# Two-layer trunk of gated RWKV, SSM, retention and LRU branches

A Trainium2 kernel in Tile, and a series of changes to it. Each change is traced through the code, then its result is given.

Each layer normalises the stream, runs four branches over 528 tokens, gates and merges them, and adds a feed-forward block. Weights arrive as `raw` tiles that `blocks8` splits into `hi` and `lo`; `dense` sums three products of them in PSUM banks of the `psd` pool. The RWKV branch takes eight head pairs in nine chunks of 64 tokens: `rwkv_front` scales the operands by the decays, `rwkv_inverse` builds the chunk matrices and inverts them in blocks, and `rwkv_back` carries the state through `SU` and `S` with the two-slot `psr` pool. TensorE multiplies, VectorE and ScalarE evacuate PSUM, and GpSimd and the DMA queues do fills, copies and spills. The kernel writes no semaphore of its own: waits come from tracked tile accesses, and `soon` and `group` only shape the scheduler's order.

## The inputs

The reference program's inputs, by name, type and shape:

~~~text
x: float32 [1, 512, 1024]
meta: float32 [16, 1024]
norm_mix: float32 [2, 1024]
norm_ffn: float32 [2, 1024]
w_in: float32 [2, 1024, 15632]
rwkv_mu: float32 [2, 3328]
rwkv_w2: float32 [2, 64, 1024]
rwkv_a2: float32 [2, 64, 1024]
rwkv_g2: float32 [2, 128, 1024]
rwkv_vec: float32 [2, 6, 1024]
rwkv_rk: float32 [2, 16, 64]
rwkv_v0: float32 [1, 1024]
rwkv_v1: float32 [1, 1024, 32]
rwkv_v2: float32 [1, 32, 1024]
ssm_conv_w: float32 [2, 4, 2048]
ssm_conv_b: float32 [2, 2048]
ssm_dt_bias: float32 [2, 16]
ssm_a_log: float32 [2, 16]
ssm_d: float32 [2, 16]
ssm_norm: float32 [2, 1024]
lru_conv_w: float32 [2, 4, 1024]
lru_conv_b: float32 [2, 1024]
lru_w_gate: float32 [2, 2, 8, 128, 128]
lru_b_gate: float32 [2, 2, 1024]
lru_lambda: float32 [2, 1024]
w_branch: float32 [2, 4, 1024, 1024]
w_out: float32 [2, 1024, 1024]
w_ffn_in: float32 [2, 1024, 5632]
w_ffn_out: float32 [2, 2816, 1024]
final_norm: float32 [1024]
~~~

## The kernel

This version passes the check below. Parts that the changes do not touch are left out, as marked.

~~~python
import math
from contextlib import ExitStack
import numpy as np
import concourse.bacc as bacc
import concourse.bass as bass
import concourse.tile as tile
from concourse import mybir
from concourse.bass_utils import run_bass_kernel_spmd
F32 = mybir.dt.float32
F32R = mybir.dt.float32r
AF = mybir.ActivationFunctionType
ALU = mybir.AluOpType
PSUM = bass.MemoryType.PSUM
MUL, ADD, SUB, MIN, MAX = ALU.mult, ALU.add, ALU.subtract, ALU.min, ALU.max
DEPTH = 2
D = 1024
NT = 8
T = 528
H2 = 264
META = 16
FH = 2816
NF = FH // 128
C64 = 9
PAD = 48
TP = T + PAD
CL = 88
NC = 6
RWKV0, SSM0, RET0, LRU0, GATE0 = 0, 3328, 6416, 9488, 11536
PCOLS = [
    ("nmix", 8), ("nffn", 8), ("fnorm", 8), ("mu", 26), ("w0", 8), ("a0", 8), ("kk", 8), ("ka", 8),
    ("lnw", 8), ("lnb", 8), ("rk", 8), ("v0", 8), ("scw", 64), ("scb", 16), ("snorm", 8), ("dsk", 8),
    ("lcw", 32), ("lcb", 8), ("lbg", 16), ("lam", 8), ("dtb", 1), ("alog", 1),
]
POFF, NPAR = {}, 0
for _n, _c in PCOLS:
    POFF[_n] = NPAR
    NPAR += _c
CCOLS = [("ident", 128), ("ones", 128), ("hb", 128), ("cent", 128), ("tri", 128), ("cau", 88),
         ("qdec", 4 * 88), ("kdec", 4 * 88), ("cdec", 4), ("cos", T), ("sin", T)]
COFF, NCST = {}, 0
for _n, _c in CCOLS:
    COFF[_n] = NCST
    NCST += _c
SOON, SOONW = 250, 300
DENSE = 5.4
OTHERS = 8 * (2 * DENSE + 2.6) + DENSE + 4 * (6 * DENSE + 10.4) + 4 * (6 * DENSE + 14.3)
F1, F2, F3 = 48.0, 33.0, 170.0
UV = 2
GK = 2, 3, 3
NCST0 = COFF["qdec"]
def _constants():
    c = np.zeros((128, NCST), np.float32)
    def put(name, a):
        a = np.asarray(a)
        c[: a.shape[0], COFF[name]:COFF[name] + a.shape[1]] = a
    i = np.arange(128)
    blk = (i[:, None] // 64 == i[None, :] // 64).astype(np.float64)
    put("ident", np.eye(128))
    put("ones", np.ones((128, 128)))
    put("hb", blk)
    put("cent", np.eye(128) - blk / 64.0)
    li = i % 64
    strict = (li[:, None] < li[None, :64]).astype(np.float64)
    incl = (li[:, None] <= li[None, :64]).astype(np.float64)
    put("tri", np.concatenate([strict, incl], axis=1))
    j = np.arange(CL)
    put("cau", 1.0 * (j[:, None] <= j[None, :]))
    lg = np.log1p(-np.exp2(-5.0 - np.repeat(np.arange(8), 64))).reshape(4, 128)
    put("qdec", np.exp((j + 1.0) * lg[:, :, None]).transpose(1, 0, 2).reshape(128, 4 * CL))
    put("kdec", 0.125 * np.exp(-(j + 1.0) * lg[:, :, None]).transpose(1, 0, 2).reshape(128, 4 * CL))
    put("cdec", np.exp(CL * lg).T)
    f = np.power(10000.0, -np.arange(32) / 32.0)
    ang = f[:, None] * np.arange(T)[None, :]
    put("cos", np.tile(np.cos(ang), (4, 1)))
    put("sin", np.tile(np.concatenate([-np.sin(ang), np.sin(ang)]), (2, 1)))
    return c
class _Em:
    def __init__(self, ctx, tc, io):
        self.ctx, self.tc, self.nc, self.io = ctx, tc, tc.nc, io
        self.reqs = []
        self.raws, self.nraw = [], 0
        self.wq = None
        self.dq = 0
    def pool(self, name, bufs, space=None, stack=None, side=None):
        kw = {} if space is None else {"space": space}
        if side:
            kw["side"] = side
        return (stack or self.ctx).enter_context(
            self.tc.tile_pool(name=name, bufs=bufs, reuse_waits="tile", **kw))
    def t(self, pool, cols, tag, bufs=None, dt=F32, parts=128):
        shape = [parts] + (list(cols) if isinstance(cols, (list, tuple)) else [cols])
        kw = {} if bufs is None else {"bufs": bufs}
        return pool.tile(shape, dt, tag=tag, name=tag, **kw)
    def soon(self, n=SOON):
        return self.tc.high_priority(offset=n)
    def setup(self):
        nc = self.nc
        self.cp = self.pool("const", 1)
        self.hp = self.pool("hn", 8)
        self.wp = self.pool("wts", 2)
        self.psd = self.pool("psd", 2, PSUM)
        self.psr = self.pool("psr", 2, PSUM)
        self.psm = self.pool("psm", 2, PSUM)
        self.cst = self.t(self.cp, NCST0, "cst")
        nc.gpsimd.dma_start(out=self.cst, in_=self.io["cst"][:, :NCST0])
        self.kb = self.t(self.cp, 8, "kb")
        vals = [1e-6, 64e-5, 1e-5, math.log(0.5), math.log(0.25), 1.0]
        self.bias = {}
        for i, v in enumerate(vals):
            nc.vector.memset(self.kb[:, i:i + 1], v)
            self.bias[v] = self.kb[:, i:i + 1]
    def c(self, name, rows=slice(0, 128)):
        w = dict(CCOLS)[name]
        return self.cst[rows, COFF[name]:COFF[name] + w]
    def par(self, name, j=0, n=1, rows=slice(0, 128)):
        o = POFF[name] + j
        return self.pt[rows, o:o + n]
    def load_params(self, l):
        self.pt = self.t(self.cp, NPAR, "par")
        self.nc.sync.dma_start(out=self.pt, in_=self.io["par"][l])
    def derive_params(self):
# ... lines 122 to 128 left out
        dv = self.t(self.cp, o, "pard")
        self.der = lambda name, j=0, n=1, rows=slice(0, 128): dv[rows, off[name] + j:off[name] + j + n]
        def ts(out, in_, a, b):
            nc.vector.tensor_scalar(out=out, in0=in_, scalar1=a, scalar2=b, op0=MUL, op1=ADD)
# ... lines 133 to 156 left out
        nc.scalar.activation(u, u, AF.Ln)
        z = self.t(pool, n, tag + "z", bufs=1, parts=parts)
        nc.vector.tensor_scalar(out=z, in0=d, scalar1=0.0, scalar2=None, op0=ALU.is_equal)
        nc.vector.tensor_tensor(out=u, in0=u, in1=z, op=ADD)
        nc.vector.tensor_tensor(out=d, in0=d, in1=z, op=ADD)
        nc.vector.reciprocal(out=d, in_=d)
        nc.vector.tensor_tensor(out=u, in0=u, in1=d, op=MUL)
        nc.vector.tensor_tensor(out=u, in0=u, in1=e, op=MUL)
        nc.vector.scalar_tensor_tensor(out=u, in0=x, scalar=0.0, in1=u, op0=MAX, op1=ADD)
        return u
    def load_raw(self):
        raw = self.t(self.wp, [8, 128], "raw", bufs=3)
        self.nc.sync.dma_start(out=raw, in_=self.io["w"][self.nraw])
        self.nraw += 1
        self.raws.append(raw)
    def blocks8(self, reqs):
        nc = self.nc
        if not self.raws:
            self.load_raw()
        raw = self.raws.pop(0)
        self.reqs.extend(reqs + [None] * (8 - len(reqs)))
        hi = self.t(self.wp, [8, 128], "whi", bufs=3, dt=F32R)
        lo = self.t(self.wp, [8, 128], "wlo", bufs=3, dt=F32R)
        n = len(reqs)
        with self.soon(SOONW):
            nc.scalar.activation(hi[:, :n], raw[:, :n], AF.Copy)
            nc.vector.tensor_tensor(out=lo[:, :n], in0=raw[:, :n], in1=hi[:, :n].bitcast(F32), op=SUB)
        return hi, lo
    def wide(self, n=T):
        ps = self.t(self.psd, [2, 512], "d")
        return ps[:, :, :H2] if n == T else ps[:, 0:1, :n]
    def bank(self, pool):
        return self.t(pool, 512, "s")
    def dense(self, src, c0, X, nk=8, tok=0, n=T, ncol=128):
        nc = self.nc
        name, idx = src
        ps = self.wide(n)
        for k0 in range(0, nk, 8):
            ks = range(k0, min(nk, k0 + 8))
            hi, lo = self.blocks8([(name, idx, k * 128, c0, ncol) for k in ks])
            for k in ks:
                for w, xi in ((hi, 0), (hi, 1), (lo, 0)):
                    xv = v2(X[k][xi][:, tok:tok + n])
                    for h in range(xv.shape[1]):
                        nc.tensor.matmul(ps[:, h], w[:, k - k0], xv[:, h],
                                         start=(k == 0 and w is hi and xi == 0), stop=(k == nk - 1 and w is lo))
        return ps
    def dense_half(self, ws, X, nk, ts):
        ps = self.t(self.psd, [2, 512], "d")[:, 0, :ts.stop - ts.start]
        for k in range(nk):
            hi, lo = ws[k // 8]
            for w, xi in ((hi, 0), (hi, 1), (lo, 0)):
                self.nc.tensor.matmul(ps, w[:, k % 8], X[k][xi][:, ts],
                                      start=(k == 0 and w is hi and xi == 0), stop=(k == nk - 1 and w is lo))
        return ps
    def split(self, x, hpool, htag, ltag, bufs=None, n=T):
        nc = self.nc
        hi = self.t(hpool, T, htag, bufs=bufs, dt=F32R)[:, :n]
        lo = self.t(hpool, T, ltag, bufs=bufs, dt=F32R)[:, :n]
        nc.scalar.activation(hi, x, AF.Copy)
        nc.vector.tensor_tensor(out=lo, in0=x, in1=hi.bitcast(F32), op=SUB)
        return hi, lo
    def halves(self, pool, pairs, use, rows=128):
        n = pairs[0][1].shape[-1]
        w = H2 if n == T else n
        for o in range(0, n, w):
            ps = self.bank(pool)[:rows, :w]
            for i, (lhsT, rhs) in enumerate(pairs):
                self.nc.tensor.matmul(ps, lhsT, rhs[:, o:o + w], start=(i == 0), stop=(i == len(pairs) - 1))
            with self.soon():
                use(ps, slice(o, o + w))
    def norm_begin(self, wname, n):
        self.nw, self.nn, self.nacc = wname, n, None
        self.U = []
    def norm_add(self, j, s, split=True, eng=None):
        nc = self.nc
        eng = eng or nc.vector
        n = self.nn
        if split:
            hi = self.t(self.hp, T, "hh", dt=F32R)[:, :n]
            lo = self.t(self.hp, T, "hl", dt=F32R)[:, :n]
            nc.scalar.activation(hi, s, AF.Copy, scale=self.par(self.nw, j))
            nc.vector.scalar_tensor_tensor(out=lo, in0=s, scalar=self.par(self.nw, j), in1=hi.bitcast(F32),
                                           op0=MUL, op1=SUB)
            self.U.append((hi, lo))
        sq = self.t(self.np, T, "nsq", bufs=3)[:, :n]
        nc.scalar.activation(sq, s, AF.Square)
# ... lines 244 to 246 left out
    def norm_end(self):
        r = self.nr = self.t(self.np, T, "nr")[:, :self.nn]
        with self.soon():
            self.halves(self.psm, [(self.c("ones"), self.nacc)], lambda ps, ts: self.nc.scalar.activation(
                r[:, ts], ps, AF.Ln, bias=self.bias[1e-6], scale=1.0 / D))
            self.nc.scalar.activation(r, r, AF.Exp, scale=-0.5)
    def normed(self, j, s):
        y = self.t(self.np, T, "nhn", bufs=2)[:, :self.nn]
        self.nc.vector.scalar_tensor_tensor(out=y, in0=s, scalar=self.par(self.nw, j), in1=self.nr, op0=MUL, op1=MUL)
        return y
    def conv(self, ps, p, tag, wcol, stride, bcol, j, bufs=None):
        nc = self.nc
        xc = self.t(p, T + 3, tag, bufs=bufs)
        nc.gpsimd.memset(xc[:, T:T + 3], 0.0)
        with self.soon():
            nc.scalar.activation(v2(xc[:, :T]), ps, AF.Identity, bias=self.par(bcol, j),
                                 scale=self.par(wcol, 3 * stride + j))
            for d in (1, 2, 3):
                nc.vector.scalar_tensor_tensor(out=v2(xc[:, d:d + T]), in0=ps,
                                               scalar=self.par(wcol, (3 - d) * stride + j),
                                               in1=v2(xc[:, d:d + T]), op0=MUL, op1=ADD)
        return xc[:, :T]
    def lru(self, l, j, X, p, out):
# ... lines 270 to 276 left out
        g1 = self.t(p, T, "g1")
        with self.soon():
            nc.scalar.activation(v2(g1), ps, AF.Square)
            nc.vector.tensor_copy(v2(yi), ps)
        yield DENSE
        ths = []
        for g in range(2):
            th = self.t(p, T, f"th{g}")
            self.halves(self.psm, [(gw[:, g], xc)], lambda ps, ts: nc.scalar.activation(
                th[:, ts], ps, AF.Tanh, bias=self.der("hlbg", g * 8 + j), scale=0.5))
            ths.append(th)
# ... lines 288 to 308 left out
    def ret_consts(self, p):
        n = NCST - NCST0
        self.rc = self.t(p, n, "rc", bufs=1)
        self.nc.gpsimd.dma_start(out=self.rc, in_=self.io["cst"][:, NCST0:])
    def rcc(self, name, rows=slice(0, 128)):
        o, w = COFF[name] - NCST0, dict(CCOLS)[name]
        return self.rc[rows, o:o + w]
    def rope(self, ps, p, tag, dec, j):
        nc = self.nc
        x = self.t(p, T, "rx", bufs=1)
        xs = self.t(p, T, "rxs", bufs=1)
        with self.soon():
            nc.scalar.activation(v2(x), ps, AF.Copy)
        for b in range(4):
            o = (b ^ 1) * 32
# ... lines 324 to 328 left out
        nc.vector.tensor_tensor(
            out=r.rearrange("p (c x) -> p c x", c=NC), in0=x.rearrange("p (c x) -> p c x", c=NC),
            in1=self.rcc(dec)[:, j * CL:(j + 1) * CL].unsqueeze(1).broadcast_to([128, NC, CL]), op=MUL)
        return r
    def transposes(self, src, use):
        nc = self.nc
        k = src.shape[0]
        for a in range(2):
            ps = self.bank(self.psm)[:CL, :3 * k]
            for c in range(3):
                o = (3 * a + c) * CL
                nc.tensor.transpose(ps[:, c * k:c * k + k], src[:, o:o + CL], self.c("ident")[:k, :k])
            with self.soon():
                use(ps, a)
    def ret(self, l, j, X, p, out):
# ... lines 344 to 366 left out
        def halfview(t, a):
            return t[:, 3 * a:3 * a + 3].rearrange("p c x -> p (c x)")
# ... lines 369 to 389 left out
        R = self.t(p, [NC, 128], "R")
# ... lines 391 to 426 left out
    def group(self, fs, after=False):
        for i, f in enumerate(fs):
            ins = f()
            ins = getattr(ins, "ins", ins)
            if i or after:
                self.tc.add_manual_dep(
                    ins, self.glast.name,
                    mybir.DependencyInfo(mybir.DependencyClass.NoSync, mybir.DependencyReason.DATA),
                    reason="accumulation groups of one bank")
            self.glast = ins
    def ssm_common(self, l, X):
        with ExitStack() as st:
            yield from self._ssm_common(l, X, self.pool("dt", 1, stack=st), self.cp)
# ... lines 440 to 478 left out
    def ssm_xbc(self, l, m, X, p, tag):
        nc = self.nc
        ps = self.dense(("w_in", l), SSM0 + 1024 + m * 128, X)
        xc = self.conv(ps, p, tag, "scw", 16, "scb", m)
        th = self.t(p, T, "M", bufs=3)
        nc.scalar.activation(th, xc, AF.Tanh, scale=0.5)
        nc.vector.scalar_tensor_tensor(out=xc, in0=th, scalar=1.0, in1=xc, op0=ADD, op1=MUL)
        return xc
    def ssm(self, l, g, X, p, out):
# ... lines 488 to 516 left out
        BT = self.t(p, [NC, 128], "BT", parts=CL)
# ... lines 518 to 527 left out
        S = self.t(p, [NC, 256], "S")
# ... lines 529 to 545 left out
        for e in range(2):
# ... lines 547 to 549 left out
            for i in range(2):
                acb = self.t(p, T, "acb")
                nc.gpsimd.dma_start(out=acb, in_=self.acd[h0 + i:h0 + i + 1].broadcast_to([128, T]))
                M = self.t(p, T, "M", bufs=3, parts=CL)
# ... lines 554 to 587 left out
        rs = self.t(p, T, "M", bufs=3)
        self.halves(self.psm, sqs, lambda ps, ts: nc.scalar.activation(
            rs[:, ts], ps, AF.Ln, bias=self.bias[1e-5], scale=1.0 / 1024))
        nc.scalar.activation(rs, rs, AF.Exp, bias=self.bias[math.log(0.5)], scale=-0.5)
# ... lines 592 to 596 left out
    def shift(self, ps, p, tag, muj, pad, bufs=None):
        nc = self.nc
        r = self.r
        if r is not None:
            y = self.t(self.np, T, "nhn", bufs=2)
            with self.soon():
                nc.vector.tensor_tensor(out=v2(y), in0=ps, in1=v2(r), op=MUL)
            ps = v2(y)
# ... lines 605 to 607 left out
        nc.gpsimd.memset(x[:, pad + T:], 0.0)
        with self.soon():
            nc.scalar.activation(v2(x[:, pad:pad + T]), ps, AF.Copy, scale=self.der("omu", muj))
            nc.vector.scalar_tensor_tensor(out=v2(x[:, pad + 1:pad + 1 + T]), in0=ps, scalar=self.par("mu", muj),
                                           in1=v2(x[:, pad + 1:pad + 1 + T]), op0=MUL, op1=ADD)
        return x[:, :pad + T]
    def rwkv_common(self, l, S, p):
# ... lines 615 to 617 left out
        nc.gpsimd.memset(self.m576, 1.0)
        nc.gpsimd.memset(self.m576.rearrange("p (c x) -> p c x", c=C64)[:, :, 0:1], 0.0)
        self.X, self.r = self.U, self.nr
        self.wdad = self.shift(self.dense(src, RWKV0 + 3072, self.X), p, "wdad", 24, 0, bufs=1)
# ... lines 622 to 625 left out
        def normed():
            self.X = [self.split(self.normed(j, S[j]), self.hp, "hh", "hl") for j in range(NT)]
            self.r = None
# ... lines 629 to 636 left out
        for j in range(NT):
# ... lines 638 to 641 left out
            for h in range(2):
                nc.tensor.matmul(acc[h], v1[:, j], v[:, PAD + h * H2:PAD + (h + 1) * H2], start=(j == 0),
                                 stop=(j == NT - 1))
        self.t32 = self.t(p, T, "t32", bufs=1, parts=32)
        for h in range(2):
            nc.scalar.activation(self.t32[:, h * H2:(h + 1) * H2], acc[h], AF.Copy)
    def rwkv_front(self, l, j, p, q):
        nc = self.nc
        m = self.psm
        src = ("w_in", l)
        V = slice(PAD, TP)
# ... lines 653 to 661 left out
        lv = lam[:, V]
        self.halves(m, [(sw[0:64, 0], self.wdad[0:64])], lambda ps, ts: nc.scalar.activation(
            lv[:, ts], ps, AF.Tanh, bias=self.der("hw0", j), scale=0.5))
        al = 0.5 * math.exp(-0.5)
# ... lines 666 to 668 left out
        E = self.t(q, [C64, 65], "E")
        nc.gpsimd.memset(E[:, :, 0:1], 1.0)
        ech3 = ech.rearrange("p (c x) -> p c x", c=C64)
        nc.scalar.activation(E[:, :, 1:], ech3, AF.Exp, scale=-1.0)
        Pc = self.t(q, C64, "Pc", bufs=2)
        nc.gpsimd.tensor_copy(Pc, E[:, :, 64])
        nc.scalar.activation(ech, ech, AF.Exp, bias=self.bias[math.log(0.5)])
        tha = self.t(p, T, "tha")
        self.halves(m, [(sw[64:128, 0], self.wdad[64:128])], lambda ps, ts: nc.scalar.activation(
            tha[:, ts], ps, AF.Tanh, bias=self.der("na0", j), scale=-0.5))
        kk = self.t(p, TP, "kkn")
        nc.scalar.activation(kk, k, AF.Copy, scale=self.par("kk", j))
        tmp = self.t(p, T, "rtmp")
        nc.scalar.activation(tmp, kk[:, V], AF.Square)
        n2 = self.t(p, TP + 1, "r")[:, :T]
        self.halves(m, [(self.c("hb"), tmp)], lambda ps, ts: nc.vector.tensor_scalar(
            out=n2[:, ts], in0=ps, scalar1=1e-24, scalar2=None, op0=MAX))
        nc.scalar.activation(tmp, n2, AF.Ln)
# ... lines 687 to 694 left out
        AR = self.t(q, [C64, 3, 64], "AR", bufs=2)
        bk = self.t(q, [C64, 3, 64], "bk")
        def c3(x):
            return x.rearrange("p (c x) -> p c x", c=C64)
        lo, hi = slice(0, 64), slice(64, 128)
        for rows, s in ((lo, 0), (hi, 2)):
            nc.vector.tensor_tensor(out=AR[rows, :, s], in0=c3(kk)[rows], in1=E[rows, :, :64], op=MUL)
            nc.vector.tensor_tensor(out=bk[rows, :, s], in0=c3(b2)[rows], in1=ech3[rows], op=MUL)
        nc.vector.tensor_tensor(out=bk[:, :, 1], in0=c3(k), in1=ech3, op=MUL)
        r = self.shift(self.dense(src, RWKV0 + j * 128, self.X), p, "r", j, PAD)
        nc.vector.tensor_tensor(out=AR[:, :, 1], in0=c3(r), in1=E[:, :, 1:], op=MUL)
        nc.vector.scalar_tensor_tensor(out=tmp, in0=r[:, V], scalar=self.par("rk", j), in1=k[:, V], op0=MUL, op1=MUL)
        if l == 0:
            v = self.shift(self.dense(src, RWKV0 + 2048 + j * 128, self.X), p, "v", 16 + j, PAD)
            nc.gpsimd.dma_start(out=self.vfd[j], in_=v[:, V])
        else:
            v = self.t(p, TP + 1, "v")[:, :TP]
            nc.gpsimd.memset(v[:, :PAD], 0.0)
# ... lines 713 to 715 left out
            thv = tha
            self.halves(m, [(sw[0:32, 1], self.t32)], lambda ps, ts: nc.scalar.activation(
                thv[:, ts], ps, AF.Tanh, bias=self.der("hv0", j), scale=0.5))
            nc.vector.tensor_tensor(out=vd, in0=vd, in1=v[:, V], op=SUB)
# ... lines 720 to 722 left out
        vv = v[:, V]
        self.halves(m, [(self.c("hb"), tmp)], lambda ps, ts: nc.vector.scalar_tensor_tensor(
            out=bv[:, ts], in0=ps, scalar=0.5, in1=vv[:, ts], op0=MUL, op1=MUL))
        return g2, AR, bk, Pc, v, bv
    def rwkv_inverse(self, l, j, fr, p, q):
        nc = self.nc
        g2, AR, bk, P, v, bv = fr
        lo, hi = slice(0, 64), slice(64, 128)
        Xm = self.t(q, [C64, 64], "Xm")
        MR = self.t(q, [C64, 2, 64], "MR")
        strict = self.c("tri")[:, :64].unsqueeze(1)
        incl = self.c("tri")[:, 64:].unsqueeze(1)
        blocks = [slice(b, b + 32) for b in range(0, 128, 32)]
        for c0 in range(0, C64, 3):
            cs = slice(c0, c0 + 3)
            for own, opp, h in ((lo, hi, 0), (hi, lo, 1)):
                ps = self.bank(self.psr)[:, :384].rearrange("p (c s x) -> p c s x", c=3, s=2)
                for c in range(c0, c0 + 3):
                    nc.tensor.matmul(ps[:, c - c0], bk[own, c, h:h + 2].rearrange("p s x -> p (s x)"),
                                     AR[own, c, h:h + 2], start=True, stop=True)
                b0, b1 = blocks[2 * h:2 * h + 2]
                nc.vector.tensor_tensor(out=Xm[b1, cs, :32], in0=ps[b1, :, h, 32:],
                                        in1=strict[b1, :, 32:].broadcast_to([32, 3, 32]), op=MUL)
                nc.vector.tensor_tensor(out=Xm[b0, cs], in0=ps[b0, :, h], in1=strict[b0].broadcast_to([32, 3, 64]),
                                        op=MUL)
                nc.vector.tensor_tensor(out=MR[:, cs, h], in0=ps[:, :, 1 - h], in1=incl.broadcast_to([128, 3, 64]),
                                        op=MUL)
                nc.vector.tensor_tensor(out=AR[opp, cs, 2 * h], in0=ps[opp, :, h],
                                        in1=strict[opp].broadcast_to([64, 3, 64]), op=MUL)
        BK = self.t(q, [C64, 2, 64], "BK")
        for c0, n in ((0, 5), (5, 4)):
            for rows, h in ((lo, 0), (hi, 1)):
                ps = self.bank(self.psr).rearrange("p (c x) -> p c x", c=8)
                for c in range(c0, c0 + n):
                    nc.tensor.transpose(ps[:, c - c0], bk[rows, c, h:h + 2].rearrange("p s x -> p (s x)"),
                                        self.c("ident", rows)[:, rows])
                nc.scalar.activation(BK[:, c0:c0 + n, h], ps[:, :n], AF.Copy)
        SU = self.t(q, [C64, 2, 64], "SU")
        nc.gpsimd.memset(SU[lo, 0, 0], 0.0)
        nc.gpsimd.memset(SU[hi, 0, 1], 0.0)
        for c0 in range(0, C64, 8):
            n = min(8, C64 - c0)
            ps = self.bank(self.psr).rearrange("p (c x) -> p c x", c=8)
            for c in range(c0, c0 + n):
                for rows, opp in ((lo, hi), (hi, lo)):
                    nc.tensor.matmul(ps[opp, c - c0], v[rows, c * 64:c * 64 + 64], self.c("cent", rows)[:, rows],
                                     start=True, stop=True)
            nc.scalar.activation(SU[hi, c0:c0 + n, 0], ps[hi, :n], AF.Copy)
            nc.scalar.activation(SU[lo, c0:c0 + n, 1], ps[lo, :n], AF.Copy)
        i = self.ninv
        self.ninv += 1
        xd = self.tc.dram_tile([C64, 128, 32], F32, name=f"xd{i}")
        nd = self.tc.dram_tile([C64, 128, 32], F32, name=f"nd{i}")
        nc.gpsimd.dma_start(out=xd.rearrange("c r t -> r c t"), in_=Xm[:, :, :32])
        nl = 4 * C64
        Xl = self.t(q, 1056, "Xl", parts=nl)
        Nl = self.t(q, 2 * TP, "NS", parts=nl)
# ... lines 780 to 783 left out
        for a in range(31, 0, -1):
            w = 32 - a
            pr = self.t(q, 288, "sm", bufs=2, parts=nl)[:, :a * w].rearrange("p (i t) -> p i t", i=a)
            nc.vector.tensor_tensor(out=pr, in0=X3[:, :a, a:a + 1].broadcast_to([nl, a, w]),
                                    in1=N3[:, a:a + 1, a:].broadcast_to([nl, a, w]), op=MUL)
            nc.vector.tensor_tensor(out=N3[:, :a, a:], in0=N3[:, :a, a:], in1=pr, op=ADD)
        nc.gpsimd.dma_start(out=nd.rearrange("c (g i) t -> (c g) (i t)", g=4), in_=Nl[:, :1024])
        NS = self.t(q, 2 * TP, "NS").rearrange("p (a c x) -> p a c x", a=2, c=C64)
        for h in range(2):
            b0, b1 = blocks[2 * h:2 * h + 2]
            nc.gpsimd.memset(NS[b1, 0, :, :32], 0.0)
            nc.gpsimd.dma_start(out=NS[b0, 0, :, :32], in_=nd[:, b0].rearrange("c r t -> r c t"))
            nc.gpsimd.dma_start(out=NS[b1, 0, :, 32:], in_=nd[:, b1].rearrange("c r t -> r c t"))
        return Xm, MR, BK, SU, NS
    def rwkv_back(self, l, j, fr, iv, p, q):
        nc = self.nc
        g2, AR, bk, P, v, bv = fr
        Xm, MR, BK, SU, NS = iv
        lo, hi = slice(0, 64), slice(64, 128)
        blocks = [slice(b, b + 32) for b in range(0, 128, 32)]
        N, S = NS[:, 0], NS[:, 1]
        NTr, G1 = (self.t(q, [C64, 32], "sm", bufs=2) for _ in range(2))
        nc.vector.transpose(NTr, N[:, :, :32])
        def bank():
            return self.bank(self.psr)[:, :C64 * 32].rearrange("p (c x) -> p c x", c=C64)
        ps = bank()
        for h in range(2):
            b0, b1 = blocks[2 * h:2 * h + 2]
            for c in range(C64):
                nc.tensor.matmul(ps[b1, c], Xm[b0, c, 32:], NTr[b0, c], start=True, stop=True)
            nc.vector.tensor_copy(G1[b1], ps[b1])
        ps = bank()
        for h in range(2):
            b0, b1 = blocks[2 * h:2 * h + 2]
            for c in range(C64):
                nc.tensor.matmul(ps[b0, c], G1[b1, c], N[b1, c, 32:], start=True, stop=True)
            nc.vector.tensor_copy(N[b0, :, 32:], ps[b0])
        nc.gpsimd.memset(S[:, 0], 0.0)
        halves = ((lo, 0, 0), (hi, 1, 2))
        for c in range(C64):
            ps = self.bank(self.psr)[:, :64]
            self.group([lambda rows=rows, h=h, s=s: nc.tensor.matmul(
                ps[rows], AR[:, c, s], SU[:, c, h], start=True, stop=True) for rows, h, s in halves[::-1]])
            G = self.t(q, 64, "G", bufs=2)
            with self.soon():
                nc.vector.tensor_copy(G, ps)
            ps = self.bank(self.psr)[:, :64]
            for rows, h, s in halves:
                nc.tensor.matmul(ps[rows], N[rows, c], G[rows], start=True, stop=True)
            with self.soon():
                nc.vector.tensor_copy(SU[lo, c, 0], ps[lo])
                nc.vector.tensor_copy(SU[hi, c, 1], ps[hi])
            if c == C64 - 1:
                break
            Pc = P[:, c:c + 1]
            if c:
                PS_ = self.t(q, 64, "PS_", bufs=2)
                nc.gpsimd.tensor_scalar(out=PS_, in0=S[:, c], scalar1=Pc, scalar2=None, op0=MUL)
            ps = self.bank(self.psr)[:, :64]
            self.group([lambda rows=rows, h=h, s=s: nc.tensor.matmul(
                ps[rows], BK[:, c, h], SU[:, c, h], start=True, stop=True) for rows, h, s in halves[::-1]])
            for rows, h in ((lo, 0), (hi, 1)):
                with self.soon():
                    if c:
                        nc.vector.scalar_tensor_tensor(out=SU[rows, c + 1, h], in0=ps[rows], scalar=Pc[rows],
                                                       in1=PS_[rows], op0=MUL, op1=ADD)
                    else:
                        nc.vector.tensor_scalar(out=SU[rows, c + 1, h], in0=ps[rows], scalar1=Pc[rows], scalar2=None,
                                                op0=MUL)
                nc.gpsimd.tensor_copy(S[rows, c + 1], SU[rows, c + 1, h])
        y = self.t(p, T, "wy")
        y2 = self.t(p, T, "wy2")
        for c0, c1 in ((0, 8), (8, 9)):
            ps = self.bank(self.psr)
            for rows, h, s in halves:
                for c in range(c0, c1):
                    o = ps[rows, (c - c0) * 64:(c - c0) * 64 + 64]
                    fs = [lambda: nc.tensor.matmul(o, SU[:, c, h], MR[:, c, h], start=(c == 0), stop=True)]
                    if c:
                        fs.insert(0, lambda: nc.tensor.matmul(o, S[rows, c], AR[rows, c, 1], start=True, stop=False))
                    self.group(fs, after=c > c0)
            a = max(c0 * 64, PAD)
            src = ps[:, a - c0 * 64:(c1 - c0) * 64]
            nc.vector.tensor_copy(y[:, a - PAD:c1 * 64 - PAD], src)
            nc.scalar.activation(y2[:, a - PAD:c1 * 64 - PAD], src, AF.Square)
        return y, y2, bv, g2
    def rwkv_finish(self, j, back):
        nc = self.nc
        y, y2, bv, g2 = back
        self.halves(self.psr, [(self.c("hb"), y2)], lambda ps, ts: nc.scalar.activation(
            y2[:, ts], ps, AF.Ln, bias=self.bias[64e-5], scale=1.0 / 64))
        nc.scalar.activation(y2, y2, AF.Exp, scale=-0.5)
        nc.vector.tensor_tensor(out=y, in0=y, in1=y2, op=MUL)
        nc.vector.scalar_tensor_tensor(out=y, in0=y, scalar=self.par("lnw", j), in1=bv, op0=MUL, op1=ADD)
        self.halves(self.psr, [(g2, self.sg)], lambda ps, ts: nc.vector.scalar_tensor_tensor(
            out=y[:, ts], in0=y[:, ts], scalar=self.par("lnb", j), in1=ps, op0=ADD, op1=MUL))
        return y
    def spill(self, name, j, y):
        d = self.tc.dram_tile([128, y.shape[-1]], F32, name=f"{name}{self.l}_{j}")
        self.nc.gpsimd.dma_start(out=d, in_=y)
        return d
    def gate(self, l, b, m, X, tp, tok, n):
        nc = self.nc
        pg = self.dense(("w_in", l), GATE0 + b * D + m * 128, X, tok=tok, n=n)
        th = self.t(tp, T, "gth")[:, :n]
        with self.soon():
            nc.scalar.activation(v2(th), pg, AF.Tanh, scale=0.5)
            return self.spill(f"g{b}", m, th)
    def branch(self, l, b, Yd, Gd, X, M, tp, yp, tok, n):
        nc = self.nc
        Y = []
# ... lines 895 to 898 left out
        for m in range(NT):
            th = self.t(tp, T, "gth")[:, :n]
            if Gd[m] is not None:
                nc.gpsimd.dma_start(out=th, in_=Gd[m])
            else:
                pg = self.dense(("w_in", l), GATE0 + b * D + m * 128, X, tok=tok, n=n)
                nc.scalar.activation(v2(th), pg, AF.Tanh, scale=0.5)
            pz = self.dense(("w_branch", (l, b)), m * 128, Y, n=n)
            if M[m] is None:
                M[m] = self.t(self.ap, T, "acc")[:, :n]
                nc.vector.scalar_tensor_tensor(out=v2(M[m]), in0=v2(th), scalar=1.0, in1=pz, op0=ADD, op1=MUL)
            else:
                nc.vector.scalar_tensor_tensor(out=v2(th), in0=v2(th), scalar=1.0, in1=pz, op0=ADD, op1=MUL)
                nc.vector.tensor_tensor(out=M[m], in0=M[m], in1=th, op=ADD)
# ... lines 913 to 915 left out
        def gate(k):
            for _ in range(k):
                b, m = next(gates, (None, None))
                if b is not None:
                    G[b][m] = self.gate(l, b, m, X, tg, tok, n)
                    yield DENSE
        def pool(name):
            self.st2.close()
            self.st2 = ExitStack()
            self.p2 = self.pool(name, 1, stack=self.st2)
# ... lines 926 to 941 left out
    def layer(self, l, S, sst, sd):
        nc = self.nc
        self.l = l
        last = l == DEPTH - 1
        tok = META if last else 0
        n = T - tok
        YA, YB, YC, YD = [], [], [], []
        G = [[None] * NT for _ in range(4)]
        with ExitStack() as st:
# ... lines 951 to 954 left out
            X = self.X
# ... lines 956 to 961 left out
            def fill():
                nonlocal left
                goal = left * (1 - slots[0] / sum(slots)) if slots else -1e9
                del slots[:1]
                while left > goal:
                    c = next(work, None)
                    if c is None:
                        break
                    left -= c
            for j in range(NT):
                iv = self.rwkv_inverse(l, j, fr, p, q)
                fill()
                bk = self.rwkv_back(l, j, fr, iv, p, q)
                YA.append(self.spill("ya", j, self.rwkv_finish(j, bk)))
                if j + 1 < NT:
                    fr = self.rwkv_front(l, j + 1, p, q)
# ... lines 978 to 981 left out
        M = [None] * NT
# ... lines 983 to 992 left out
        MX = [self.split(M[m], self.hp, "hh", "hl", n=n) for m in range(NT)]
# ... lines 994 to 996 left out
        with ExitStack() as st:
            p = self.pool("res", 3, stack=st)
            self.norm_begin("nffn", n)
            for m in range(NT):
# ... lines 1001 to 1003 left out
                o = self.t(self.sp, T, "acc")[:, :n]
                with self.soon():
                    nc.vector.scalar_tensor_tensor(out=v2(o), in0=ps, scalar=0.5, in1=v2(s), op0=MUL, op1=ADD)
                S2.append(o)
# ... lines 1008 to 1073 left out
    def stream(self):
        sst = ExitStack()
        self.sp = self.pool("s", 8, stack=sst)
        self.np = self.pool("norm", 1, stack=sst)
        return sst
    def trunk(self):
# ... lines 1080 to 1082 left out
        S = []
# ... lines 1084 to 1102 left out
def v2(ap):
    return ap.rearrange("p (h t) -> p h t", h=2 if ap.shape[-1] == T else 1)
NBLK = DEPTH * (122 * 8 + 8 + 256 + 64 + 44 * 8 + 24 * 8)
def _params(a):
    par = np.zeros((DEPTH, 128, NPAR), np.float32)
    def put(l, name, v):
        v = v.reshape(-1, 128).T
        par[l, :, POFF[name]:POFF[name] + v.shape[1]] = v
# ... lines 1111 to 1131 left out
def _pack(a, reqs):
    w = np.zeros((NBLK // 8, 128, 8, 128), np.float32)
    for i, r in enumerate(reqs):
        if r is not None:
            name, idx, k0, c0, n = r
            w[i // 8, :, i % 8, :n] = a[name][idx][k0:k0 + 128, c0:c0 + n]
    return w
def kernel(**inputs):
# ... lines 1140 to 1155 left out
    io = {k: nc.dram_tensor(k, v.shape, F32, kind="ExternalInput").ap() for k, v in arrays.items()}
    io["w"] = nc.dram_tensor("w", (NBLK // 8, 128, 8, 128), F32, kind="ExternalInput").ap()
    io["out"] = nc.dram_tensor("out", (NT, 128, T - META), F32, kind="ExternalOutput").ap()
# ... lines 1159 to 1168 left out
~~~

## The check

Each version is built for the chip and then run in the instruction-level simulator with its race detector on. The run must end, and the outputs must be finite and agree with the reference within bounds. A version can fail by a data race (a PSUM bank conflict among them), a semaphore race, a deadlock, NaN or inf, wrong values, a read of memory that it has not written, or a refusal by the build. The simulator fills memory that was never written with NaN and refuses most reads of bytes that still belong to an earlier tile. Tile gives a tile its slot at its first write; tiles of one tag take their slots in the order in which the code first writes them, while other ready work may be reordered; a deadlock over slots is found when the kernel is built.

## Change 1, to the kernel above

~~~diff
--- before.py
+++ after.py
@@ -840,16 +840,15 @@
                 PS_ = self.t(q, 64, "PS_", bufs=2)
                 nc.gpsimd.tensor_scalar(out=PS_, in0=S[:, c], scalar1=Pc, scalar2=None, op0=MUL)
             ps = self.bank(self.psr)[:, :64]
-            self.group([lambda rows=rows, h=h, s=s: nc.tensor.matmul(
-                ps[rows], BK[:, c, h], SU[:, c, h], start=True, stop=True) for rows, h, s in halves[::-1]])
+            for rows, h, s in halves:
+                nc.tensor.matmul(ps[rows], BK[:, c, h], SU[:, c, h], start=True, stop=True)
             for rows, h in ((lo, 0), (hi, 1)):
-                with self.soon():
-                    if c:
-                        nc.vector.scalar_tensor_tensor(out=SU[rows, c + 1, h], in0=ps[rows], scalar=Pc[rows],
-                                                       in1=PS_[rows], op0=MUL, op1=ADD)
-                    else:
-                        nc.vector.tensor_scalar(out=SU[rows, c + 1, h], in0=ps[rows], scalar1=Pc[rows], scalar2=None,
-                                                op0=MUL)
+                if c:
+                    nc.vector.scalar_tensor_tensor(out=SU[rows, c + 1, h], in0=ps[rows], scalar=Pc[rows],
+                                                   in1=PS_[rows], op0=MUL, op1=ADD)
+                else:
+                    nc.vector.tensor_scalar(out=SU[rows, c + 1, h], in0=ps[rows], scalar1=Pc[rows], scalar2=None,
+                                            op0=MUL)
                 nc.gpsimd.tensor_copy(S[rows, c + 1], SU[rows, c + 1, h])
         y = self.t(p, T, "wy")
         y2 = self.t(p, T, "wy2")
~~~

The change issues the two BK matmuls of the state update in a plain loop, without self.group, and writes SU[rows, c + 1, h] at ordinary priority. Two things are to be checked: whether the two start=True matmuls into halves of one ps bank are independent of each other's order, and whether the psr and PS_ slots are still released in an order that lets the build finish.

The loop issues `BK[:, c, 0]` with `SU[:, c, 0]` into `ps[lo]` and `BK[:, c, 1]` with `SU[:, c, 1]` into `ps[hi]`. Each contracts 128 partitions and writes 64: quadrants 0 and 1, then 2 and 3. A start clears written bits per bank and written quadrant, and each product is finished by its single matmul, so neither touches a sum of the other. The update for `lo` reads `ps[lo]`, the one for `hi` reads `ps[hi]`, and both still compute `ps` times `Pc`, plus `PS_` after chunk 0.

The BK bank takes the `psr` slot of the chunk's AR bank, released by the copy to `G`. The next AR bank takes the N bank's slot, released by the copies into `SU`; the next N bank takes the BK bank's slot, released by the two updates. `PS_` has two slots: chunk c waits for the updates of chunk c - 2. `PS_` reads `S[:, c]`, copied in chunk c - 1. All of these lines precede their waiters in the code, so ordinary priority changes timing and leaves no slot waiting on later work.

Verdict: it passes the check.

Result: the version passed the check.

## Change 2, to the kernel above

~~~diff
--- before.py
+++ after.py
@@ -817,7 +817,7 @@
             b0, b1 = blocks[2 * h:2 * h + 2]
             for c in range(C64):
                 nc.tensor.matmul(ps[b0, c], G1[b1, c], N[b1, c, 32:], start=True, stop=True)
-            nc.vector.tensor_copy(N[b0, :, 32:], ps[b0])
+            nc.scalar.activation(N[b0, :, 32:], ps[b0], AF.Copy)
         nc.gpsimd.memset(S[:, 0], 0.0)
         halves = ((lo, 0, 0), (hi, 1, 2))
         for c in range(C64):
~~~

The change moves the copy of ps[b0] into N[b0, :, 32:] from VectorE to ScalarE, as an AF.Copy activation. Two things are to be checked: whether ScalarE's read of ps for one h is kept apart from TensorE's writes to the same bank and quadrant, and whether N[b0, :, 32:] is complete before the matmuls of the chunk loop read N[rows, c].

For h = 0 nine matmuls write `ps[b0]` at partitions 0-31, quadrant 0; for h = 1 nine write partitions 64-95, quadrant 2. The activation for one h reads only the quadrant that its own nine matmuls filled, and it waits for them as a tracked read after write. While ScalarE reads quadrant 0, the only other writes to this tile go to quadrant 2. The Trainium skill, page "PSUM — Partial Sum Buffer", states that different quadrants of one bank may be accessed together, and the scheduler besides keeps accesses of one tensor's bank apart. Source and destination are fp32 and 32 by 9 by 32, so the copy carries the same values.

`N[rows, c]` has four blocks per half. The left block of `b0` and the right block of `b1` come by DMA from `nd`, the left block of `b1` is a `memset` to 0.0, and the right block of `b0` is this activation. It writes `b0`, while the matmuls before it read `N[b1, c, 32:]`, other partitions. The chunk loop's matmuls read `N[rows, c]` and so wait for ScalarE's completion through the tracked dependency.

Verdict: it passes the check.

Result: the version passed the check.

## Change 3, on top of change 1

~~~diff
--- before.py
+++ after.py
@@ -41,7 +41,7 @@
 for _n, _c in CCOLS:
     COFF[_n] = NCST
     NCST += _c
-SOON, SOONW = 250, 300
+SOON = 1000
 DENSE = 5.4
 OTHERS = 8 * (2 * DENSE + 2.6) + DENSE + 4 * (6 * DENSE + 10.4) + 4 * (6 * DENSE + 14.3)
 F1, F2, F3 = 48.0, 33.0, 170.0
@@ -91,8 +91,8 @@
         shape = [parts] + (list(cols) if isinstance(cols, (list, tuple)) else [cols])
         kw = {} if bufs is None else {"bufs": bufs}
         return pool.tile(shape, dt, tag=tag, name=tag, **kw)
-    def soon(self, n=SOON):
-        return self.tc.high_priority(offset=n)
+    def soon(self):
+        return self.tc.high_priority(offset=SOON)
     def setup(self):
         nc = self.nc
         self.cp = self.pool("const", 1)
@@ -178,7 +178,7 @@
         hi = self.t(self.wp, [8, 128], "whi", bufs=3, dt=F32R)
         lo = self.t(self.wp, [8, 128], "wlo", bufs=3, dt=F32R)
         n = len(reqs)
-        with self.soon(SOONW):
+        with self.soon():
             nc.scalar.activation(hi[:, :n], raw[:, :n], AF.Copy)
             nc.vector.tensor_tensor(out=lo[:, :n], in0=raw[:, :n], in1=hi[:, :n].bitcast(F32), op=SUB)
         return hi, lo
@@ -749,6 +749,9 @@
                                         op=MUL)
                 nc.vector.tensor_tensor(out=AR[opp, cs, 2 * h], in0=ps[opp, :, h],
                                         in1=strict[opp].broadcast_to([64, 3, 64]), op=MUL)
+        for rows, h in ((lo, 0), (hi, 1)):
+            b = bk[rows, :, h:h + 2].rearrange("p c s x -> p c (s x)")
+            nc.gpsimd.tensor_tensor(out=b, in0=b, in1=P[rows].unsqueeze(2).broadcast_to([64, C64, 128]), op=MUL)
         BK = self.t(q, [C64, 2, 64], "BK")
         for c0, n in ((0, 5), (5, 4)):
             for rows, h in ((lo, 0), (hi, 1)):
@@ -822,33 +825,26 @@
         halves = ((lo, 0, 0), (hi, 1, 2))
         for c in range(C64):
             ps = self.bank(self.psr)[:, :64]
-            self.group([lambda rows=rows, h=h, s=s: nc.tensor.matmul(
-                ps[rows], AR[:, c, s], SU[:, c, h], start=True, stop=True) for rows, h, s in halves[::-1]])
+            self.group([lambda rows=rows, h=h, s=s: nc.tensor.matmul(ps[rows], AR[:, c, s], SU[:, c, h], start=True, stop=True)
+                        for rows, h, s in halves[::-1]])
             G = self.t(q, 64, "G", bufs=2)
-            with self.soon():
-                nc.vector.tensor_copy(G, ps)
+            nc.vector.tensor_copy(G, ps)
             ps = self.bank(self.psr)[:, :64]
             for rows, h, s in halves:
                 nc.tensor.matmul(ps[rows], N[rows, c], G[rows], start=True, stop=True)
-            with self.soon():
-                nc.vector.tensor_copy(SU[lo, c, 0], ps[lo])
-                nc.vector.tensor_copy(SU[hi, c, 1], ps[hi])
+            nc.vector.tensor_copy(SU[lo, c, 0], ps[lo])
+            nc.vector.tensor_copy(SU[hi, c, 1], ps[hi])
             if c == C64 - 1:
                 break
-            Pc = P[:, c:c + 1]
-            if c:
-                PS_ = self.t(q, 64, "PS_", bufs=2)
-                nc.gpsimd.tensor_scalar(out=PS_, in0=S[:, c], scalar1=Pc, scalar2=None, op0=MUL)
             ps = self.bank(self.psr)[:, :64]
-            for rows, h, s in halves:
-                nc.tensor.matmul(ps[rows], BK[:, c, h], SU[:, c, h], start=True, stop=True)
+            self.group([lambda rows=rows, h=h, s=s: nc.tensor.matmul(ps[rows], BK[:, c, h], SU[:, c, h], start=True, stop=True)
+                        for rows, h, s in halves[::-1]])
             for rows, h in ((lo, 0), (hi, 1)):
                 if c:
-                    nc.vector.scalar_tensor_tensor(out=SU[rows, c + 1, h], in0=ps[rows], scalar=Pc[rows],
-                                                   in1=PS_[rows], op0=MUL, op1=ADD)
+                    nc.vector.scalar_tensor_tensor(out=SU[rows, c + 1, h], in0=S[rows, c], scalar=P[rows, c:c + 1],
+                                                   in1=ps[rows], op0=MUL, op1=ADD)
                 else:
-                    nc.vector.tensor_scalar(out=SU[rows, c + 1, h], in0=ps[rows], scalar1=Pc[rows], scalar2=None,
-                                            op0=MUL)
+                    nc.vector.tensor_copy(SU[rows, c + 1, h], ps[rows])
                 nc.gpsimd.tensor_copy(S[rows, c + 1], SU[rows, c + 1, h])
         y = self.t(p, T, "wy")
         y2 = self.t(p, T, "wy2")
~~~

The change scales bk by P in place before the BK transposes, drops PS_ so the update adds ps to P times S, and sets one priority offset of 1000 while removing some soon blocks. Two things are to be checked: whether the scaling falls after every matmul that needs unscaled bk and reaches each transposed element once, and whether the slots can be granted without deadlock under the new priorities.

The loop over `c0` issues 18 matmuls that read `bk[own, c, h:h + 2]`. The multiply stands after that loop and writes `bk` in place, so its writes wait for those reads. The transposes follow, read `bk[rows, c, h:h + 2]` and wait for the multiply. It covers `bk[lo, :, 0:2]` and `bk[hi, :, 1:3]`, two disjoint ranges and exactly what is transposed, so each element is scaled once. `P` runs over the partitions of `bk`, which become the output rows of the BK matmul. Thus `ps` already carries P; chunk 0 copies it, and later chunks add `S[rows, c]` times `P`. That is the sum of the version it starts from, with one PSUM input per VectorE instruction.

The multiply takes no new tile, and `PS_` with its two slots is gone. In `psr` the BK bank reuses the AR bank's slot after the copy to `G`, the next AR bank reuses the N bank's slot after the copies into `SU`, and the next N bank reuses the BK bank's slot after the updates. These releases stand earlier in the code than the waits. The offset 1000 only ranks ready instructions, so no slot wait turns into a circle.

Verdict: it passes the check.

Result: the version passed the check.

## Change 4, on top of change 3

~~~diff
--- before.py
+++ after.py
@@ -749,9 +749,8 @@
                                         op=MUL)
                 nc.vector.tensor_tensor(out=AR[opp, cs, 2 * h], in0=ps[opp, :, h],
                                         in1=strict[opp].broadcast_to([64, 3, 64]), op=MUL)
-        for rows, h in ((lo, 0), (hi, 1)):
-            b = bk[rows, :, h:h + 2].rearrange("p c s x -> p c (s x)")
-            nc.gpsimd.tensor_tensor(out=b, in0=b, in1=P[rows].unsqueeze(2).broadcast_to([64, C64, 128]), op=MUL)
+        nc.gpsimd.tensor_tensor(out=bk.rearrange("p c s x -> p c (s x)"), in0=bk.rearrange("p c s x -> p c (s x)"),
+                                in1=P.unsqueeze(2).broadcast_to([128, C64, 192]), op=MUL)
         BK = self.t(q, [C64, 2, 64], "BK")
         for c0, n in ((0, 5), (5, 4)):
             for rows, h in ((lo, 0), (hi, 1)):
~~~

The change replaces the two per-half scalings of bk by P with one gpsimd multiply over all 128 partitions and all three s positions. Two things are to be checked: whether every element of bk that the multiply reads, bk[lo, :, 2] and bk[hi, :, 0] included, has been written in this tile, and whether the elements transposed into BK are scaled once, after the earlier matmuls read them.

`bk` is a 128 by 9 by 3 by 64 tile that `rwkv_front` fills with three products: `bk[rows, :, s]` for `(lo, 0)` and `(hi, 2)`, and `bk[:, :, 1]` on all partitions. Those give `lo` positions 0 and 1 and `hi` positions 1 and 2. The blocks `bk[lo, :, 2]` and `bk[hi, :, 0]`, each 64 partitions by 9 by 64 elements, lie outside all three. The new multiply takes `bk.rearrange("p c s x -> p c (s x)")` as `in0`, all 192 columns of every chunk on all 128 partitions, so one third of its input is memory that this tile never received. The simulator refuses that read at the first head pair, before any transpose into `BK` runs.

The second place holds. The multiply follows the 18 matmuls that read `bk` and precedes the transposes, and it reaches each element once. The transposes read only `bk[lo, c, 0:2]` and `bk[hi, c, 1:3]`, so the products made from unwritten memory would be used by nothing. No result would depend on them; only the simulator's rule on unwritten memory is broken.

Verdict: it reads memory that it has not written, or goes out of bounds.

Result: the version read memory that it had not written, or went out of bounds.

~~~text
RuntimeError: Attempt to read data for sbuf tensor bk_509 (id: 99) accessed memory that's partially uninitialized
~~~

## Change 5, to the kernel above

~~~diff
--- before.py
+++ after.py
@@ -811,7 +811,7 @@
             b0, b1 = blocks[2 * h:2 * h + 2]
             for c in range(C64):
                 nc.tensor.matmul(ps[b1, c], Xm[b0, c, 32:], NTr[b0, c], start=True, stop=True)
-            nc.vector.tensor_copy(G1[b1], ps[b1])
+            nc.scalar.activation(G1[b1], ps[b1], AF.Copy)
         ps = bank()
         for h in range(2):
             b0, b1 = blocks[2 * h:2 * h + 2]
~~~

The change moves the copy of ps[b1] into G1[b1] from VectorE to ScalarE, as an AF.Copy activation. Two things are to be checked: whether G1[b1] is written in its own sm slot before the matmuls into the second ps read it, and whether ScalarE's read of ps[b1] is kept apart from TensorE's writes to the same bank and quadrant.

`NTr` and `G1` are two tiles of tag `sm` with `bufs=2`. They follow the 31 `pr` tiles of the inversion loop, so `NTr` takes the slot of the `pr` for a = 2 and `G1` that for a = 1. Both are released by additions into `N3`, printed earlier. The activation for h = 0 is the first write of `G1`; it needs matmuls that read `NTr`, which is already placed in the other slot. The matmuls into the second `ps` read `G1[b1, c]` for their own h, all 32 by 9 by 32 elements written by one activation, so TensorE waits for ScalarE on a tracked edge.

In the first `ps`, h = 0 writes partitions 32-63, quadrant 1, and h = 1 writes 96-127, quadrant 3. The activation of one h waits for its nine matmuls and reads only their quadrant. TensorE's writes for the other h go to another quadrant, and the scheduler also orders accesses to one tensor's bank. The second `ps` is the other `psr` slot, another bank. The copy is fp32 to fp32 on the same partitions, so `G1` receives the same values.

Verdict: it passes the check.

Result: the version passed the check.

## Change 6, on top of change 3

~~~diff
--- before.py
+++ after.py
@@ -833,18 +833,23 @@
             for rows, h, s in halves:
                 nc.tensor.matmul(ps[rows], N[rows, c], G[rows], start=True, stop=True)
             nc.vector.tensor_copy(SU[lo, c, 0], ps[lo])
-            nc.vector.tensor_copy(SU[hi, c, 1], ps[hi])
+            nc.scalar.activation(SU[hi, c, 1], ps[hi], AF.Copy)
             if c == C64 - 1:
                 break
+            Pc = P[:, c:c + 1]
+            if c:
+                PS_ = self.t(q, 64, "PS_", bufs=2)
+                nc.gpsimd.tensor_scalar(out=PS_, in0=S[:, c], scalar1=Pc, scalar2=None, op0=MUL)
             ps = self.bank(self.psr)[:, :64]
-            self.group([lambda rows=rows, h=h, s=s: nc.tensor.matmul(ps[rows], BK[:, c, h], SU[:, c, h], start=True, stop=True)
-                        for rows, h, s in halves[::-1]])
+            for rows, h, s in halves:
+                nc.tensor.matmul(ps[rows], BK[:, c, h], SU[:, c, h], start=True, stop=True)
             for rows, h in ((lo, 0), (hi, 1)):
                 if c:
-                    nc.vector.scalar_tensor_tensor(out=SU[rows, c + 1, h], in0=S[rows, c], scalar=P[rows, c:c + 1],
-                                                   in1=ps[rows], op0=MUL, op1=ADD)
+                    nc.vector.scalar_tensor_tensor(out=SU[rows, c + 1, h], in0=ps[rows], scalar=Pc[rows],
+                                                   in1=PS_[rows], op0=MUL, op1=ADD)
                 else:
-                    nc.vector.tensor_copy(SU[rows, c + 1, h], ps[rows])
+                    nc.vector.tensor_scalar(out=SU[rows, c + 1, h], in0=ps[rows], scalar1=Pc[rows], scalar2=None,
+                                            op0=MUL)
                 nc.gpsimd.tensor_copy(S[rows, c + 1], SU[rows, c + 1, h])
         y = self.t(p, T, "wy")
         y2 = self.t(p, T, "wy2")
~~~

The change copies ps[hi] into SU[hi, c, 1] on ScalarE, issues the BK matmuls without self.group, and restores the update that multiplies ps by Pc and adds PS_. Two things are to be checked: whether ScalarE's read of ps[hi] and VectorE's read of ps[lo] are kept off one bank and quadrant, and whether the BK term of SU[rows, c + 1, h] carries P exactly once.

`SU[lo, c, 0]` is copied by VectorE from `ps[lo]`, partitions 0-63, and `SU[hi, c, 1]` by ScalarE from `ps[hi]`, partitions 64-127. These are quadrants 0 and 1 against 2 and 3, so the two engines never share a bank and quadrant; besides, the scheduler orders accesses to one tensor's bank. Both copies wait for their matmul. The two BK matmuls also write separate quadrants, each with a complete product, so leaving out `self.group` harms nothing.

In `rwkv_inverse` the version it starts from still multiplies `bk[rows, :, h:h + 2]` by `P[rows]` before the transposes, so `BK` carries P and `ps` is already P times the product. The update now computes `ps` times `Pc` plus `PS_`, where `PS_` is `S[:, c]` times `Pc`. The carried state gets P once, but the BK term gets P squared; chunk 0 does the same through `tensor_scalar`. This holds in all eight updates of every head pair in both layers. The damped state enters the next chunk's `ps` and, through `S[rows, c]`, the output `y`, so from chunk 1 on the values are finite and disagree with the reference.

Verdict: it gives wrong values.

Result: the version gave wrong values.

~~~text
output 0 (1, 512, 1024): relative error 6.479e-02 (under 2e-2 is asked for); farthest at (0, 192, 382): -17.764875411987305 for -30.744243621826172
~~~

## Change 7, on top of change 3

~~~diff
--- before.py
+++ after.py
@@ -749,9 +749,6 @@
                                         op=MUL)
                 nc.vector.tensor_tensor(out=AR[opp, cs, 2 * h], in0=ps[opp, :, h],
                                         in1=strict[opp].broadcast_to([64, 3, 64]), op=MUL)
-        for rows, h in ((lo, 0), (hi, 1)):
-            b = bk[rows, :, h:h + 2].rearrange("p c s x -> p c (s x)")
-            nc.gpsimd.tensor_tensor(out=b, in0=b, in1=P[rows].unsqueeze(2).broadcast_to([64, C64, 128]), op=MUL)
         BK = self.t(q, [C64, 2, 64], "BK")
         for c0, n in ((0, 5), (5, 4)):
             for rows, h in ((lo, 0), (hi, 1)):
~~~

The change removes the gpsimd multiply of bk by P in rwkv_inverse and leaves the state update in rwkv_back as it stands. Two things are to be checked: whether P still holds this head's values when scalar=P[rows, c:c + 1] is last read, and whether the BK term in SU[rows, c + 1, h] has the factor of P that the recurrence requires.

`Pc` is written once per head pair by `nc.gpsimd.tensor_copy(Pc, E[:, :, 64])` into a tag with `bufs=2`. Its last readers are the updates of chunk 7. `rwkv_front` for the next pair is called after `rwkv_back`, and its `Pc` takes the other slot, so P is intact at each read.

`E[:, :, 1:]` is exp(-`ech`), and P is its last column. `ech` is then replaced by exp(`ech` + ln 0.5), which is 0.5 / E. Both products in `bk` carry that factor, so `BK` contains 0.5 / E, reaching 0.5 / P at a chunk's last token. The state must be P times the sum of `S` and the BK product. The update now adds bare `ps` to P times `S`, and chunk 0 copies bare `ps`. The growth 1 / E enters uncancelled in each of the eight updates, and each state goes through `AR` and `N` into the next `SU`, which `BK` multiplies again, so it compounds. The state enters the output bank through `S[rows, c]`, and `AF.Square` of `src` doubles its exponent: above about 1.8e19 the square overflows fp32, and `y2` receives inf.

Verdict: it produces NaN or inf.

Result: the version produced NaN or inf.

~~~text
NonfiniteError: dt.float32@s_1545_set+48:[[512, 128], [1, 464]]_acted has 2364 nonfinite elements, 3.980334051724138%
~~~
